# A change to a kernel

A Trainium2 kernel in Tile for eight cores. Each change is traced through the code before it is run; then its result is given, and at the end why.

## The inputs

From the reference program:

~~~python
D_MODEL = 1024
BATCH = 1
SEQ = 1024
DEPTH = 2
GRID_W = 64
CTX_LEN = 256
N_MIXERS = 3
N_HEADS = 16
N_KV_HEADS = 4
HEAD_DIM = D_MODEL // N_HEADS
Q_PER_KV = N_HEADS // N_KV_HEADS
QKV_DIM = (N_HEADS + 2 * N_KV_HEADS) * HEAD_DIM
ATTN_SCALE = HEAD_DIM ** -0.5
ROPE_THETA = 10000.0
BLOCK_Q = 128
WINDOW = 128
NA_WIN_H = 8
NA_WIN_W = 16
N_GROUPS = 4
EXPERTS_PER_GROUP = 8
N_EXPERTS = N_GROUPS * EXPERTS_PER_GROUP
TOP_K_IN_GROUP = 2
EXPERT_HIDDEN = D_MODEL // 2
MOE_BLOCK = 128
NORM_EPS = 1e-6
NEG_INF = -1e30
N_A_LAYERS = (DEPTH + N_MIXERS - 1) // N_MIXERS
N_B_LAYERS = (DEPTH + N_MIXERS - 2) // N_MIXERS
N_C_LAYERS = DEPTH // N_MIXERS
kernel_name = 'hybrid_dit_window_dense_natten_hmoe'
_drawn_inputs = setup_float32
def setup_float32(seed: int = 0) -> dict:
    key = jax.random.key(0)
    ks = jax.random.split(key, 24)
    def nrm(k, shape, s):
        return jax.random.normal(k, shape, jnp.float32) * s
    d, f, hd = D_MODEL, EXPERT_HIDDEN, N_HEADS * HEAD_DIM
    return {
        'x': nrm(ks[0], (BATCH, SEQ, d), 1.0),
        'c': nrm(ks[1], (BATCH, d), 1.0),
        'ctx': nrm(ks[2], (BATCH, CTX_LEN, d), 1.0),
        'c_ctx': nrm(ks[3], (d,), 1.0),
        'w_ada': nrm(ks[4], (DEPTH, d, 6 * d), 0.5 * d ** -0.5),
        'b_ada': nrm(ks[5], (DEPTH, 6 * d), 0.02),
        'g_attn': 1.0 + nrm(ks[6], (DEPTH, d), 0.05),
        'w_qkv': nrm(ks[7], (DEPTH, d, QKV_DIM), d ** -0.5),
        'w_o': nrm(ks[8], (DEPTH, hd, d), hd ** -0.5),
        'sink_a': nrm(ks[9], (N_A_LAYERS, N_HEADS), 1.0),
        'gq_b': 1.0 + nrm(ks[10], (N_B_LAYERS, HEAD_DIM), 0.05),
        'gk_b': 1.0 + nrm(ks[11], (N_B_LAYERS, HEAD_DIM), 0.05),
        'rpb_c': nrm(ks[12], (N_C_LAYERS, N_HEADS, 2 * NA_WIN_H - 1, 2 * NA_WIN_W - 1), 0.5),
        'g_ffn': 1.0 + nrm(ks[13], (DEPTH, d), 0.05),
        'w_group': nrm(ks[14], (DEPTH, d, N_GROUPS), d ** -0.5),
        'b_group': nrm(ks[15], (DEPTH, N_GROUPS), 0.01),
        'w_router': nrm(ks[16], (DEPTH, d, N_EXPERTS), d ** -0.5),
        'b_router': nrm(ks[17], (DEPTH, N_EXPERTS), 0.01),
        'w_gate': nrm(ks[18], (DEPTH, N_EXPERTS, d, f), d ** -0.5),
        'w_up': nrm(ks[19], (DEPTH, N_EXPERTS, d, f), d ** -0.5),
        'w_down': nrm(ks[20], (DEPTH, N_EXPERTS, f, d), f ** -0.5),
        'g_final': 1.0 + nrm(ks[21], (d,), 0.05),
    }
def setup_float32(seed=0):
    import zlib
    import numpy as np
    out = dict(_drawn_inputs(seed))
    spreads = {}
    factors = {'g_attn': 6.578,
     'sink_a': 8.0,
     'gq_b': 8.0,
     'gk_b': 8.0,
     'b_group': 8.0,
     'b_router': 6.091}
    for name, (base, spread) in spreads.items():
        noise = np.random.default_rng([zlib.crc32(name.encode()), seed]).standard_normal(out[name].shape)
        drawn = base * np.exp(spread * noise) if base else spread * noise
        out[name] = __import__('jax').numpy.asarray(drawn.astype(out[name].dtype))
    for name, factor in factors.items():
        out[name] = (out[name] * factor).astype(out[name].dtype)
    return out
def setup_inputs():
    return {k: jnp.asarray(v).astype(jnp.bfloat16) for k, v in setup_float32(0).items()}
~~~

## The kernel

This version passes the check below. Parts that the changes do not touch are left out, as marked.

~~~python
import numpy as np
import concourse.bass as bass
import concourse.tile as tile
from concourse import mybir
from concourse.mybir import ActivationFunctionType as AF, AluOpType as ALU, AxisListType as AX
dt = mybir.dt
BF, F16, F32, I32, U32 = dt.bfloat16, dt.float16, dt.float32, dt.int32, dt.uint32
RG = [list(range(8))]
CORES = ("core_a", "core_b", "hbm")
EPS = 1e-6
def input_shard_spec():
    return {
# ... lines 13 to 34 left out
        for half in range(2):
# ... lines 36 to 52 left out
def kernel(tc, ins, outs):
# ... lines 54 to 60 left out
    V, S, G, T = nc.vector, nc.scalar, nc.gpsimd, nc.tensor
    def bc(ap, n):
        return ap.unsqueeze(len(ap.shape)).broadcast_to([*ap.shape, n])
    def bcm(ap, n):
        return ap.unsqueeze(1).broadcast_to([ap.shape[0], n, *ap.shape[1:]])
# ... lines 66 to 69 left out
    P = es.enter_context(tc.sbuf_pool(name="P", bufs=1))
    PS = es.enter_context(tc.psum_pool(name="PS", bufs=1))
    DR = es.enter_context(tc.tile_pool(name="DR", bufs=1, space=bass.MemoryType.DRAM))
    def psA(name="psA", dtype=F32):
        return PS.tile([128, 512 if dtype == F32 else 1024], dtype, name=name, tag="A", bufs=3)
    def psB(name="psB", dtype=F32):
        return PS.tile([128, 512 if dtype == F32 else 1024], dtype, name=name, tag="B", bufs=3)
    def psC(name="psC", dtype=F32):
        return PS.tile([128, 512 if dtype == F32 else 1024], dtype, name=name, tag="C", bufs=2)
# ... lines 79 to 81 left out
    ident16 = P.tile([128, 128], F16, name="ident16")
    V.tensor_copy(ident16[:], identf[:])
    identb = P.tile([128, 128], BF, name="identb")
# ... lines 85 to 89 left out
    ones16 = P.tile([128, 128], F16, name="ones16")
# ... lines 91 to 100 left out
    iota_f = P.tile([128, 128], F32, name="iota_f")
    G.iota(iota_f[:], pattern=[[1, 128]], base=0, channel_multiplier=0, allow_small_or_imprecise_dtypes=True)
    iota16 = P.tile([128, 128], F16, name="iota16")
    V.tensor_copy(iota16[:], iota_f[:])
    pcol = P.tile([128, 1], F32, name="pcol")
# ... lines 106 to 110 left out
    rowsA = P.tile([44, 128], BF, name="rowsA")
    rowsB = P.tile([26, 128], BF, name="rowsB")
    dma = nc.sync.dma_start
    WE = P.tile([128, 5, 12288], BF, name="WE")
    wada = WE[:, 4].rearrange("p (l k f) -> p l k f", l=2, k=8)
# ... lines 116 to 119 left out
    xT = P.tile([128, 8, 160], F32, name="xT")
    modT = P.tile([128, 2, 48, 2], F32, name="modT")
    vecs = P.tile([128, 72], F32, name="vecs")
    GA = P.tile([128, 2, 2, 8, 2], F32, name="GA")
    gfin = vecs[:, 60:68]
    cosin = P.tile([128, 2, 128], F32, name="cosin")
    masks = P.tile([128, 4, 128], BF, name="masks")
    sinkb = P.tile([128, 16], BF, name="sinkb")
# ... lines 128 to 134 stand in the diff
    vdc = [DR.tile([256, 256], F16, name=f"vdc{l}") for l in range(2)]
    NTs = [1280, 1024]
    hfds = [DR.tile([NTs[l] + 128, 1024], BF, name=f"hfd{l}") for l in range(2)]
    d2s = [DR.tile([NTs[l] + 128, 1024], BF, name=f"d2_{l}") for l in range(2)]
# ... lines 139 to 145 left out
    def load_wo(l):
        w = ins["w_o"][l].rearrange("(k p) f -> p k f", p=128)
        for a in (0, 4):
            dma(out=wo_v[:, a:a + 4], in_=w[:, a:a + 4])
    def load_expert(l, e):
        dma(out=WE[:, e, 0:4096].rearrange("p (k f) -> p k f", k=8), in_=ins["w_gate"][l, e].rearrange("(k p) f -> p k f", p=128))
        dma(out=WE[:, e, 4096:8192].rearrange("p (k f) -> p k f", k=8), in_=ins["w_up"][l, e].rearrange("(k p) f -> p k f", p=128))
        dma(out=WE[:, e, 8192:12288].rearrange("p (k f) -> p k f", k=4), in_=ins["w_down"][l, e].rearrange("(k p) f -> p k f", p=128))
    def zero_fill(l):
# ... lines 155 to 160 stand in the diff
        dma(out=rowsA[0:8, :], in_=ins["c"][0].rearrange("(a b) -> a b", b=128))
# ... lines 162 to 172 stand in the diff
        dma(out=rowsB[16:24, :], in_=ins["g_final"][:].rearrange("(a b) -> a b", b=128))
        for hh in range(2):
            dma(out=rowsB[24:25, hh * 64:hh * 64 + 64], in_=ins["gq_b"][:, :])
            dma(out=rowsB[25:26, hh * 64:hh * 64 + 64], in_=ins["gk_b"][:, :])
        load_wqkv(0, 1)
        dma(out=masks[:], in_=mk_d[bass.ds(pid, 1)].rearrange("a p c t -> (a p) c t"))
        dma(out=wada[:, 1], in_=wad[1])
        for s in (0, 9):
            dma(out=kdl[s], in_=zt[:, 0:512].bitcast(F16))
            dma(out=vdl[s], in_=zt[:, 0:256].bitcast(F16))
# ... lines 183 to 219 stand in the diff
        V.tensor_copy(xT[:, :, 0:128], pt[:].rearrange("p (k t) -> p k t", t=128))
        pt2 = psC("pt_c", BF)
# ... lines 222 to 233 stand in the diff
        S.activation(ms[:, 0:n], ss[:, 0:n], AF.Ln, bias=epsc[:, 0:1], scale=1.0 / 1024)
        rs = W.tile([128, 160], F32, name="rs", tag="rs")
        S.activation(rs[:, 0:n], ms[:, 0:n], AF.Exp, scale=-0.5)
        return rs
    def norm_mod(W, l, j, n, out32, out16, dtype=BF):
# ... lines 239 to 241 left out
        dst = out16 if out32 is None else out32
        for hf in range(2):
            ks = slice(4 * hf, 4 * hf + 4)
# ... lines 245 to 254 left out
    def attention(l, after_kv):
        W = es2.enter_context(tc.sbuf_pool(name=f"AT{l}", bufs=1, reuse_waits="tile"))
        nT = 160
        e1 = ExitStack()
        W1 = e1.enter_context(tc.sbuf_pool(name=f"A1{l}", bufs=1, reuse_waits="tile"))
        wqkv = wq[l]
        hh16 = W1.tile([128, 8, 160], F16, name="hh16")
        if l == 0:
# ... lines 263 to 265 left out
            for hf in range(2):
                ks = slice(4 * hf, 4 * hf + 4)
# ... lines 268 to 317 left out
        if l == 0:
# ... lines 319 to 332 left out
            with tc.collective(replica_groups=RG, shared_outs=[kdl[:], kdc[:], vdl[:], vdc[0][:]], sems=1) as cc:
                (r,) = cc.sems
                inc = cc.remote_dma_broadcast_einops(kdl[1:9], kls[:].rearrange("p g t -> p (g t)"), remote_sem=r, repeat="R p f -> S R p f")
                inc += cc.remote_dma_broadcast_einops(kdc[:], kcs[:].rearrange("p g t -> p (g t)"), remote_sem=r, repeat="R p f -> S R p f")
                inc += cc.remote_dma_broadcast_einops(vdl[1:9], vsend[:, 0, :], remote_sem=r, repeat="R p f -> S R p f")
                inc += cc.remote_dma_broadcast_einops(vdc[0][:].rearrange("(r p) f -> r p f", p=32), vsend[0:32, 1, :], remote_sem=r, repeat="R p f -> S R p f")
                cc.wait_inc(r, inc, acquire=[kdl[:], kdc[:], vdl[:], vdc[0][:]])
            nkb = 5
            vt = W.tile([128, nkb, 4, 65], F16, name="vt")
# ... lines 342 to 345 left out
            K1c = W.tile([128, 4, 256], F16, name="K1c")
            K2c = W.tile([128, 4, 256], F16, name="K2c")
# ... lines 348 to 356 left out
        else:
# ... lines 358 to 366 left out
            nkb = 10
            vt = W.tile([128, nkb, 4, 65], F16, name="vt")
            G.memset(vt[:, :, :, 64:65], 1.0)
            proj_v()
            with tc.collective(replica_groups=RG, shared_outs=[kdst, vt[:, 0:8, :, 0:64], vdc[1][:]], sems=1) as cc:
                (r,) = cc.sems
                inc = cc.remote_dma_broadcast_einops(kdst.rearrange("p r g t -> p r (g t)"), ksend[:].rearrange("p g t -> p (g t)"), remote_sem=r, repeat="R p f -> S p R f")
                inc += cc.remote_dma_broadcast_einops(vdc[1][:].rearrange("(r p) f -> r p f", p=32), vsend[0:32, 1, :], remote_sem=r, repeat="R p f -> S R p f")
                inc += cc.remote_dma_broadcast_einops(vt[:, 0:8, :, 0:64], vsend[:, 0, :].rearrange("p (g d) -> p g d", d=64), remote_sem=r, repeat="R p g d -> S p R g d")
                cc.wait_inc(r, inc, acquire=[kdst, vt[:, 0:8, :, 0:64], vdc[1][:]])
        for j in range(2):
            dma(out=vt[:, nkb - 2 + j, :, 0:64], in_=vdc[l][j * 128:(j + 1) * 128, :].rearrange("p (g d) -> p g d", d=64))
        for grp in groups[1:]:
# ... lines 380 to 385 stand in the diff
            QP1 = W.tile([128, 16, 128], F16, name="QP1")
            QC1 = W.tile([128, 16, 32], F16, name="QC1")
            QC2 = W.tile([128, 16, 32], F16, name="QC2")
            Q2 = W.tile([128, 16, 128], F16, name="Q2")
            QP2 = W.tile([128, 16, 128], F16, name="QP2")
# ... lines 391 to 401 left out
        else:
            Q1 = W.tile([128, 16, 128], F16, name="Q1_1")
            QP1 = W.tile([128, 16, 128], F16, name="QP1_1")
# ... lines 405 to 410 left out
            kc1 = W.tile([128, 4, 256], F16, name="kc1")
            V.tensor_copy(kc1[:].rearrange("p g (r t) -> p g r t", t=32), kall[:, :, :, 128:160].rearrange("p r g t -> p g r t"))
        e1.close()
        W = es2.enter_context(tc.sbuf_pool(name=f"A2{l}", bufs=1, reuse_waits="tile"))
# ... lines 415 to 473 stand in the diff
                    ks = slice((kb - 3) * 128, (kb - 2) * 128)
                    k1 = K1[:, kb, g, :] if lat else K1c[:, g, ks]
                    k2 = K2[:, kb, g, :] if lat else K2c[:, g, ks]
                    T.matmul(st[:], k1, (Q1 if lat else QP1)[:, gs, :], start=True, stop=False)
# ... lines 478 to 485 left out
            op = psC("op")
            o3 = op[:, 0:260].rearrange("p (h d) -> p h d", d=65)
            for hh in range(4):
                for kb in range(nkb):
# ... lines 490 to 536 stand in the diff
            y3 = yp[:, 0:480].rearrange("p (c t) -> p c t", t=160)
            for m in ms_:
                for k in range(8):
                    T.matmul(y3[:, m - m0, 0:nq], wo_v[:, k, m * 128:(m + 1) * 128], oT[:, k, 0:nq], start=k == 0, stop=k == 7)
            for m in ms_:
# ... lines 542 to 548 stand in the diff
        NT = 8 * nT
        C = 10 if l == 0 else 8
        segs = [(0, 128), (128, 160)][:TT]
        hfd, d2 = hfds[l], d2s[l]
# ... lines 553 to 558 stand in the diff
            for k in range(8):
                T.transpose(tp[0:b - a, k * 128:(k + 1) * 128], hb[:, k, a:b], identb[:])
            V.tensor_copy(htok[0:b - a, t, 0:512], tp[0:b - a, 0:512])
            S.activation(htok[0:b - a, t, 512:1024], tp[0:b - a, 512:1024], AF.Copy)
        with tc.collective(replica_groups=RG, shared_outs=[hfd[0:NT]], sems=1) as cc:
            (r,) = cc.sems
            inc = cc.remote_dma_broadcast_einops(hfd[0:1024].rearrange("(r p) f -> r p f", p=128), htok[:, 0, :], remote_sem=r, repeat="R p f -> S R p f")
            if TT == 2:
                inc += cc.remote_dma_broadcast_einops(hfd[1024:1280].rearrange("(r p) f -> r p f", p=32), htok[0:32, 1, :], remote_sem=r, repeat="R p f -> S R p f")
            cc.wait_inc(r, inc, acquire=[hfd[0:NT]])
        L = W.tile([128, TT, 36], F32, name="L")
        V.memset(L[:], 0.0)
        lp = psC("lp")
# ... lines 572 to 578 stand in the diff
            return W.tile(shape, dtype, name=name)
        m4 = wt([128, TT], "m4")
        V.tensor_reduce(m4[:], L[:, :, 0:4], AX.X, ALU.max)
# ... lines 582 to 611 left out
        gs = W.tile([128, C, 4], F32, name="gs")
        gc = W.tile([32, 8, 4], F32, name="gc")
        with tc.collective(replica_groups=RG, shared_outs=[gs[:, 0:8]] + [gc[:]] * (TT - 1), sems=1) as cc:
            (r,) = cc.sems
            inc = cc.remote_dma_broadcast_einops(gs[:, 0:8], gw[:, 0, :], remote_sem=r, rearrange="R p (S e) -> S p R e", sizes={"e": 4})
            if TT == 2:
                inc += cc.remote_dma_broadcast_einops(gc[:], gw[0:32, 1, :], remote_sem=r, rearrange="R p (S e) -> S p R e", sizes={"e": 4})
            cc.wait_inc(r, inc, acquire=[gs[:, 0:8]] + [gc[:]] * (TT - 1))
# ... lines 620 to 627 left out
        for c in range(C - 1):
            T.matmul(p3[:, c + 1:C, :], ones16[0:128, 0:128], bcm(M16[:, c, :], C - 1 - c), start=False, stop=c == C - 2)
        cp = psC("cp")
        for c in range(C):
# ... lines 632 to 654 stand in the diff
        pos = wt([128, C, 4], "pos")
        V.tensor_copy(pos[:], p3)
        far = wt([128, C, 4], "far")
        V.tensor_scalar(far[:], M16[:], -5000.0, 5000.0, op0=ALU.mult, op1=ALU.add)
        pst = wt([128, C, 4], "pst")
        V.tensor_tensor(pst[:], pos[:], far[:], op=ALU.add)
# ... lines 661 to 667 stand in the diff
        V.tensor_scalar(lowm[:], pst[:], 128.0, 10000.0, op0=ALU.is_lt, op1=ALU.mult)
        V.tensor_tensor(pov[:], pov[:], lowm[:], op=ALU.add)
# ... lines 670 to 685 stand in the diff
            lt = u([128, 5], "lt")
            V.memset(lt[:, 4:5], 0.0)
            V.memset(lt[:, 0:1], 1.0)
            V.tensor_scalar(lt[:, 1:4], ob[:, 1:4], bsc, None, op0=ALU.is_le)
            V.tensor_tensor(sel[:], lt[:, 0:4], lt[:, 1:5], op=ALU.subtract)
            pr = u([128, C, 4], "pr")
            pf = u([128, C], "pf")
            V.tensor_tensor(pr[:], pov[:], bcm(sel[:], C), op=ALU.mult)
# ... lines 694 to 776 stand in the diff
            ffn(lookup_float(bcur[:], WBk, "x"), er, WBk)
            V.tensor_scalar(bcur[:], bcur[:], 1.0, None, op0=ALU.add)
        eb.close()
        W = es2.enter_context(tc.sbuf_pool(name=f"MC{l}", bufs=1, reuse_waits="tile"))
        rc = W.tile([128, TT, 8, 1024], BF, name="rc")
        rcs = [rc[0:b - a, t] for t, (a, b) in enumerate(segs)]
        with tc.collective(replica_groups=RG, shared_outs=rcs, sems=1) as cc:
            (r,) = cc.sems
            inc = 0
            for t, (a, b) in enumerate(segs):
                src = d2[8 * a:8 * b].rearrange("(s p) f -> s p f", p=b - a)
                inc += cc.remote_dma_broadcast_einops(rcs[t], src, remote_sem=r, rearrange="R S p f -> S p R f")
            cc.wait_inc(r, inc, acquire=rcs)
        for m0 in (0, 3, 6):
            ms_ = range(m0, min(m0 + 3, 8))
            yp = psB("yc")
            y3 = yp[:, 0:480].rearrange("p (c t) -> p c t", t=160)
            for m in ms_:
                for t, (a, b) in enumerate(segs):
                    for s in range(8):
                        T.matmul(y3[:, m - m0, a:b], rc[0:b - a, t, s, m * 128:(m + 1) * 128], identb[0:b - a, 0:b - a], start=s == 0, stop=s == 7)
            for m in ms_:
# ... lines 799 to 816 stand in the diff
                load_expert(l, e)
            zero_fill(l)
        attention(l, after_kv)
# ... lines 820 to 826 left out
    with tc.sbuf_pool(name="FIN", bufs=1, reuse_waits="tile") as W:
# ... lines 828 to 830 left out
        hb = W.tile([128, 8, 128], BF, name="hbfin")
        V.tensor_tensor(hb[:], h[:], bc(gfin, 128), op=ALU.mult)
        tp = psC("tp_f", BF)
# ... lines 834 to 838 left out
        with tc.collective(replica_groups=RG, shared_outs=[fa[:]], sems=1) as cc:
            (r,) = cc.sems
            inc = cc.remote_dma_broadcast_einops(fa[:], fo[:], remote_sem=r, repeat="R p f -> S p R f")
            cc.wait_inc(r, inc, acquire=[fa[:]])
        dma(out=out[0].rearrange("(r p) f -> p r f", p=128), in_=fa[:])
    es.close()
~~~

## The check

Each version is built for the chip and then run in the instruction-level simulator with its race detector on. The run must end, and the outputs must be finite and agree with the reference within bounds. A version can fail by a data race, a semaphore race, a deadlock, NaN or inf, wrong values, a read of memory that it has not written, or a refusal by the build. The simulator fills memory that was never written with NaN and refuses most reads of bytes that still belong to an earlier tile. Tile gives a tile its slot at its first write; tiles of one tag take their slots in the order in which the code first writes them, while other ready work may be reordered; a deadlock over slots is found when the kernel is built.

## Change 1, to the kernel above

~~~diff
--- before.py
+++ after.py
@@ -128,7 +128,6 @@
     sinkc = P.tile([128, 4], BF, name="sinkc")
     rbias = P.tile([128, 2, 36], BF, name="rbias")
     wr = P.tile([128, 2, 8, 36], BF, name="wr")
-    wrf = P.tile([128, 2, 8, 36], F32, name="wrf")
     kdl = DR.tile([10, 128, 512], F16, name="kdl")
     kdc = DR.tile([8, 128, 128], F16, name="kdc")
     vdl = DR.tile([10, 128, 256], F16, name="vdl")
@@ -155,6 +154,34 @@
         NT = NTs[l]
         dma(out=hfds[l][NT:NT + 128, :], in_=zt[:])
         dma(out=d2s[l][:].rearrange("(a p) f -> p a f", p=128), in_=bcm(zt[:], (NT + 128) // 128))
+    def lnexp_after(inst):
+        with tc.issue_after(inst.ins):
+            S.preload_act_table_set("natural_log_exp_and_others")
+    silh = P.tile([128, 8, 4], F16, name="silh")
+    def mod_part(l):
+        mps = psA("mps")
+        mp4 = mps[:, 0:24].rearrange("p (m f) -> p m f", f=4)
+        for m in range(6):
+            for k in range(8):
+                T.matmul(mp4[:, m, :], wada[:, l, k, m * 128:(m + 1) * 128], silh[:, k, :], start=k == 0, stop=k == 7)
+        msum = P.tile([128, 6, 4], F32, name=f"msum{l}")
+        V.tensor_copy(msum[:], mp4)
+        msend = P.tile([128, 6, 2], F32, name=f"msend{l}")
+        V.tensor_tensor(msend[:], msum[:, :, 0:2], msum[:, :, 2:4], op=ALU.add)
+        V.tensor_tensor(msend[:], msend[:], bc(vecs[:, 16 + 6 * l:22 + 6 * l], 2), op=ALU.add)
+        with tc.collective(replica_groups=RG, shared_outs=[modT[:, l]], sems=1) as cc:
+            (r,) = cc.sems
+            inc = cc.remote_dma_broadcast_einops(modT[:, l].rearrange("p (r m) t -> p r (m t)", r=8), msend[:].rearrange("p a b -> p (a b)"), remote_sem=r, repeat="R p f -> S p R f")
+            cc.wait_inc(r, inc, acquire=[modT[:, l]])
+        V.scalar_tensor_tensor(GA[:, l, 0], modT[:, l, 8:16, :], 1.0, bc(vecs[:, 28 + 8 * l:36 + 8 * l], 2), op0=ALU.add, op1=ALU.mult)
+    def mod_rest():
+        mod_part(1)
+        load_wo(0)
+        pt = psC("pt_rowsB", BF)
+        T.transpose(pt[:, 0:26], rowsB[:], identb[0:26, 0:26])
+        V.tensor_copy(vecs[:, 44:70], pt[:, 0:26])
+        for l in range(2):
+            V.scalar_tensor_tensor(GA[:, l, 1], modT[:, l, 32:40, :], 1.0, bc(vecs[:, 44 + 8 * l:52 + 8 * l], 2), op0=ALU.add, op1=ALU.mult)
     with tc.sbuf_pool(name="ADA", bufs=1) as pa:
         xtok = pa.tile([128, 1024], BF, name="xtok")
         ctok = pa.tile([32, 1024], BF, name="ctok")
@@ -162,11 +189,11 @@
         dma(out=rowsA[8:16, :], in_=ins["c_ctx"][:].rearrange("(a b) -> a b", b=128))
         dma(out=rowsA[16:28, :], in_=ins["b_ada"][:].rearrange("l (a b) -> (l a) b", b=128))
         dma(out=rowsA[28:44, :], in_=ins["g_attn"][:].rearrange("l (a b) -> (l a) b", b=128))
+        dma(out=xtok[:], in_=ins["x"][0])
+        dma(out=ctok[:], in_=ins["ctx"][0])
         wad = [ins["w_ada"][l].rearrange("(k p) f -> p k f", p=128) for l in range(2)]
         for a in (0, 4):
             dma(out=wada[:, 0, a:a + 4], in_=wad[0][:, a:a + 4])
-        dma(out=xtok[:], in_=ins["x"][0])
-        dma(out=ctok[:], in_=ins["ctx"][0])
         load_wqkv(0, 0)
         dma(out=cosin[:], in_=cs_d[bass.ds(pid, 1)].rearrange("a p c t -> (a p) c t"))
         dma(out=rowsB[0:16, :], in_=ins["g_ffn"][:].rearrange("l (a b) -> (l a) b", b=128))
@@ -183,37 +210,6 @@
         dma(out=sinkb[:], in_=rowb(ins["sink_a"][0:1, :], 128))
         for hh in range(4):
             dma(out=sinkc[hh * 32:hh * 32 + 32, :], in_=rowb(ins["sink_a"][0:1, :].rearrange("a (g h) -> a g h", h=4)[:, :, hh], 32))
-        pt = psC("pt_rows", BF)
-        T.transpose(pt[:, 0:44], rowsA[:], identb[0:44, 0:44])
-        V.tensor_copy(vecs[:, 0:44], pt[:, 0:44])
-        sil = pa.tile([128, 16], F32, name="sil")
-        S.activation(sil[:], vecs[:, 0:16], AF.Silu)
-        silh = pa.tile([128, 8, 4], F16, name="silh")
-        s3 = sil[:].rearrange("p (t k) -> p k t", t=2)
-        V.tensor_copy(silh[:, :, 0:2], s3)
-        V.tensor_tensor(silh[:, :, 2:4], s3, silh[:, :, 0:2], op=ALU.subtract)
-        for l in range(2):
-            mps = psA("mps")
-            mp4 = mps[:, 0:24].rearrange("p (m f) -> p m f", f=4)
-            for m in range(6):
-                for k in range(8):
-                    T.matmul(mp4[:, m, :], wada[:, l, k, m * 128:(m + 1) * 128], silh[:, k, :], start=k == 0, stop=k == 7)
-            msum = pa.tile([128, 6, 4], F32, name=f"msum{l}")
-            V.tensor_copy(msum[:], mp4)
-            msend = pa.tile([128, 6, 2], F32, name=f"msend{l}")
-            V.tensor_tensor(msend[:], msum[:, :, 0:2], msum[:, :, 2:4], op=ALU.add)
-            V.tensor_tensor(msend[:], msend[:], bc(vecs[:, 16 + 6 * l:22 + 6 * l], 2), op=ALU.add)
-            with tc.collective(replica_groups=RG, shared_outs=[modT[:, l]], sems=1) as cc:
-                (r,) = cc.sems
-                inc = cc.remote_dma_broadcast_einops(modT[:, l].rearrange("p (r m) t -> p r (m t)", r=8), msend[:].rearrange("p a b -> p (a b)"), remote_sem=r, repeat="R p f -> S p R f")
-                cc.wait_inc(r, inc, acquire=[modT[:, l]])
-            V.scalar_tensor_tensor(GA[:, l, 0], modT[:, l, 8:16, :], 1.0, bc(vecs[:, 28 + 8 * l:36 + 8 * l], 2), op0=ALU.add, op1=ALU.mult)
-        load_wo(0)
-        pt = psC("pt_rowsB", BF)
-        T.transpose(pt[:, 0:26], rowsB[:], identb[0:26, 0:26])
-        V.tensor_copy(vecs[:, 44:70], pt[:, 0:26])
-        for l in range(2):
-            V.scalar_tensor_tensor(GA[:, l, 1], modT[:, l, 32:40, :], 1.0, bc(vecs[:, 44 + 8 * l:52 + 8 * l], 2), op0=ALU.add, op1=ALU.mult)
         pt = psC("pt_x", BF)
         for k in range(8):
             T.transpose(pt[:, k * 128:(k + 1) * 128], xtok[:, k * 128:(k + 1) * 128], identb[:])
@@ -222,12 +218,23 @@
         for k in range(8):
             T.transpose(pt2[:, k * 32:(k + 1) * 32], ctok[:, k * 128:(k + 1) * 128], identb[0:32, 0:32])
         V.tensor_copy(xT[:, :, 128:160], pt2[:, 0:256].rearrange("p (k t) -> p k t", t=32))
+        pt = psC("pt_rows", BF)
+        T.transpose(pt[:, 0:44], rowsA[:], identb[0:44, 0:44])
+        V.tensor_copy(vecs[:, 0:44], pt[:, 0:44])
+        sil = pa.tile([128, 16], F32, name="sil")
+        lnexp_after(S.activation(sil[:], vecs[:, 0:16], AF.Silu))
+        s3 = sil[:].rearrange("p (t k) -> p k t", t=2)
+        V.tensor_copy(silh[:, :, 0:2], s3)
+        V.tensor_tensor(silh[:, :, 2:4], s3, silh[:, :, 0:2], op=ALU.subtract)
+        mod_part(0)
     def rstd_of(W, n, dtype=BF):
         sq = W.tile([128, 8, 160], dtype, name="sq", tag="sq")
         on = onesf if dtype is F32 else onesb
         ss = psC("ss")
         for a, b in ((0, 3), (3, 6), (6, 8)):
-            S.activation(sq[:, a:b, 0:n], xT[:, a:b, 0:n], AF.Square)
+            si = S.activation(sq[:, a:b, 0:n], xT[:, a:b, 0:n], AF.Square)
+            if a == 0:
+                lnexp_after(si)
             for k in range(a, b):
                 T.matmul(ss[:, 0:n], on[:], sq[:, k, 0:n], start=k == 0, stop=k == 7)
         ms = W.tile([128, 160], F32, name="ms", tag="ms")
@@ -380,6 +387,9 @@
             proj(grp)
             rope(grp[0], len(grp))
         after_kv()
+        if l == 0:
+            V.tensor_scalar(gqk[:, 0:1], vecs[:, 68:69], 0.125, None, op0=ALU.mult)
+            V.tensor_copy(gqk[:, 1:2], vecs[:, 69:70])
         nq = 160 if l == 0 else 128
         if l == 0:
             Q1 = W.tile([128, 16, 128], F16, name="Q1")
@@ -415,59 +425,57 @@
         osb = W.tile([128, 16, 64], F16, name="osb")
         oT = W.tile([128, 8, 160], F16, name="oT")
         nm_all = W.tile([128, 16], F16, name="nm_all")
-        def push_rows(nm, ncol, dsts):
-            D = W.tile([128, 4, 128], F16, name="D", tag="D", bufs=2)
-            V.tensor_tensor(D[:, 0:ncol, :], bcm(ident16[:], ncol), bc(nm, 128), op=ALU.mult)
+        mxs = W.tile([128, 16, 3], F32, name="mxs")
+        if l == 0:
+            esk = W.tile([128, 16], F32, name="esk")
+            V.tensor_copy(mxs[:, :, 2], sinkb[:])
+        def push_rows(cols, n, dsts):
             rp = psA("rp")
-            T.matmul(rp[:, 0:ncol * 128], ones16[:], D[:, 0:ncol, :].rearrange("p a b -> p (a b)"), start=True, stop=True)
+            for i, c in enumerate(cols):
+                T.matmul(rp[:, i * 128:(i + 1) * 128], c.broadcast_to([128, 128]), ident16[:], start=True, stop=True)
             for dst, eng in dsts:
+                src_ = rp[64:65, 0:n].rearrange("p (a b) -> p a b", b=dst.shape[2])
                 if eng is S:
-                    S.activation(dst, rp[64:65, 0:ncol * 128].rearrange("p (a b) -> p a b", b=dst.shape[2]), AF.Copy)
+                    S.activation(dst, src_, AF.Copy)
                 else:
-                    V.tensor_copy(dst, rp[64:65, 0:ncol * 128].rearrange("p (a b) -> p a b", b=dst.shape[2]))
-        for g in range(4):
-            mx = W.tile([128, 4, 4], F32, name="mx", tag="mx", bufs=2)
-            if l == 0:
-                for hh in range(4):
-                    hd = 4 * g + hh
+                    V.tensor_copy(dst, src_)
+        def scores_max(g):
+            gs = slice(4 * g, 4 * g + 4)
+            for hh in range(4):
+                hd = 4 * g + hh
+                if l == 0:
                     sp = psA("sp_lat")
                     T.matmul(sp[:, 0:384], Q1[:, hd, :], K1[:, :, g, :], start=True, stop=False)
                     T.matmul(sp[:, 0:128], identb[:], masks[:, 0, :], start=False, stop=False)
                     T.matmul(sp[:, 256:384], identb[:], masks[:, 1, :], start=False, stop=True)
-                    V.tensor_reduce(mx[:, 0, hh:hh + 1], sp[:, 0:384], AX.X, ALU.max)
-                for h2 in range(2):
-                    sp = psA("sp_ctx")
-                    for hh in range(2):
-                        T.matmul(sp[:, hh * 256:hh * 256 + 256], QP1[:, 4 * g + 2 * h2 + hh, 0:128], K1c[:, g, :], start=True, stop=True)
-                    V.tensor_reduce(mx[:, 1, 2 * h2:2 * h2 + 2], sp[:].rearrange("p (h k) -> p h k", k=256), AX.X, ALU.max)
-                V.tensor_tensor(mx[:, 0], mx[:, 0], mx[:, 1], op=ALU.max)
-                V.tensor_tensor(mx[:, 0], mx[:, 0], sinkb[:, 4 * g:4 * g + 4], op=ALU.max)
-            else:
-                for hh in range(4):
-                    hd = 4 * g + hh
+                    V.tensor_reduce(mxs[:, hd, 0:1], sp[:, 0:384], AX.X, ALU.max)
+                else:
                     for b in range(2):
                         sp = psA("sp")
                         T.matmul(sp[:], Q1[:, hd, :], kall[:, 4 * b:4 * b + 4, g, 0:128], start=True, stop=True)
-                        V.tensor_reduce(mx[:, b, hh:hh + 1], sp[:], AX.X, ALU.max)
-                for h2 in range(2):
-                    sp = psA("sp")
-                    for hh in range(2):
-                        T.matmul(sp[:, hh * 256:hh * 256 + 256], QP1[:, 4 * g + 2 * h2 + hh, :], kc1[:, g, :], start=True, stop=True)
-                    V.tensor_reduce(mx[:, 2, 2 * h2:2 * h2 + 2], sp[:].rearrange("p (h k) -> p h k", k=256), AX.X, ALU.max)
-                V.tensor_tensor(mx[:, 0], mx[:, 0], mx[:, 1], op=ALU.max)
-                V.tensor_tensor(mx[:, 0], mx[:, 0], mx[:, 2], op=ALU.max)
-            nm = nm_all[:, 4 * g:4 * g + 4]
-            V.tensor_scalar(nm, mx[:, 0], -1.0, None, op0=ALU.mult)
+                        V.tensor_reduce(mxs[:, hd, b:b + 1], sp[:], AX.X, ALU.max)
+            kc_ = K1c if l == 0 else kc1
+            for h2 in range(2):
+                sp = psA("sp_ctx")
+                hd = 4 * g + 2 * h2
+                for hh in range(2):
+                    T.matmul(sp[:, hh * 256:hh * 256 + 256], QP1[:, hd + hh, 0:128], kc_[:, g, :], start=True, stop=True)
+                V.tensor_reduce(mxs[:, hd:hd + 2, 1 + l], sp[:].rearrange("p (h k) -> p h k", k=256), AX.X, ALU.max)
+            nm = nm_all[:, gs]
+            V.tensor_reduce(nm, mxs[:, gs, :], AX.X, ALU.max)
+            V.tensor_scalar(nm, nm, -1.0, None, op0=ALU.mult)
+            cols = [nm_all[:, 4 * g + i:4 * g + i + 1] for i in range(4)]
+            if l == 0:
+                push_rows(cols, 512, [(Q2[64:65, gs, :], S), (QP2[64:65, gs, 0:128], S)])
+                V.tensor_tensor(esk[:, gs], sinkb[:, gs], nm, op=ALU.add)
+                S.activation(esk[:, gs], esk[:, gs], AF.Exp)
+            else:
+                push_rows(cols, 512, [(Q1[64:65, gs, :], S), (QP1[64:65, gs, :], V)])
+        def attend(g):
             gs = slice(4 * g, 4 * g + 4)
-            if l == 0:
-                push_rows(nm, 4, [(Q2[64:65, gs, :], S), (QP2[64:65, gs, 0:128], V)])
-                esk = W.tile([128, 4], F32, name="esk", tag="esk", bufs=2)
-                V.tensor_tensor(esk[:], sinkb[:, gs], nm, op=ALU.add)
-                S.activation(esk[:], esk[:], AF.Exp)
-            else:
-                push_rows(nm, 4, [(Q1[64:65, gs, :], S), (QP1[64:65, gs, :], V)])
             pT = W.tile([128, nkb, 512], F16, name="pT", tag="pT", bufs=2)
-            for kb in range(nkb):
+            order = range(nkb) if l == 1 else (1, 0, 2, 3, 4)
+            for kb in order:
                 st = psB("st")
                 if l == 0:
                     lat = kb < 3
@@ -490,47 +498,70 @@
                     T.matmul(o3[:, hh, :], pT[:, kb, hh * 128:hh * 128 + 128], vt[:, kb, g, :], start=kb == 0, stop=kb == nkb - 1)
             den = W.tile([128, 4], F32, name="den", tag="den", bufs=2)
             if l == 0:
-                V.tensor_tensor(den[:], o3[:, :, 64], esk[:], op=ALU.add)
+                V.tensor_tensor(den[:], o3[:, :, 64], esk[:, gs], op=ALU.add)
                 V.reciprocal(den[:], den[:])
             else:
                 V.reciprocal(den[:], o3[:, :, 64])
             V.tensor_tensor(osb[:, gs, :], o3[:, :, 0:64], bc(den[:], 64), op=ALU.mult)
-            if l == 0:
+            tp = psC("tp_o", F16)
+            for c in range(2):
+                hd = 4 * g + 2 * c
+                T.transpose(tp[:, c * 128:(c + 1) * 128], osb[:, hd:hd + 2, :].rearrange("p h d -> p (h d)"), ident16[:])
+            S.activation(oT[:, 2 * g:2 * g + 2, 0:128], tp[:, 0:256].rearrange("p (c t) -> p c t", t=128), AF.Copy)
+        def ctx_max():
+            mc = W.tile([128, 4], F32, name="mc")
+            for gp in range(2):
                 sp = psA("sp_cc")
-                T.matmul(sp[:, 0:256], QC1[:, gs, :], K1c[:, g, :], start=True, stop=True)
-                mc = W.tile([128, 1], F32, name="mc", tag="mc", bufs=2)
-                V.tensor_reduce(mc[:], sp[:, 0:256], AX.X, ALU.max)
-                V.tensor_tensor(mc[:], mc[:], sinkc[:, g:g + 1], op=ALU.max)
-                nmc = W.tile([128, 1], F16, name="nmc", tag="nmc", bufs=2)
-                V.tensor_scalar(nmc[:], mc[:], -1.0, None, op0=ALU.mult)
-                push_rows(nmc[:], 1, [(QC2[64:65, gs, :], V)])
-                ec = W.tile([128, 1], F32, name="ec", tag="ec", bufs=2)
-                V.tensor_tensor(ec[:], sinkc[:, g:g + 1], nmc[:], op=ALU.add)
-                S.activation(ec[:], ec[:], AF.Exp)
+                for j in range(2):
+                    g = 2 * gp + j
+                    T.matmul(sp[:, j * 256:j * 256 + 256], QC1[:, 4 * g:4 * g + 4, :], K1c[:, g, :], start=True, stop=True)
+                V.tensor_reduce(mc[:, 2 * gp:2 * gp + 2], sp[:].rearrange("p (h k) -> p h k", k=256), AX.X, ALU.max)
+            V.tensor_tensor(mc[:], mc[:], sinkc[:], op=ALU.max)
+            nmc = W.tile([128, 4], F16, name="nmc")
+            V.tensor_scalar(nmc[:], mc[:], -1.0, None, op0=ALU.mult)
+            push_rows([nmc[:, g:g + 1] for g in range(4)], 512, [(QC2[64:65, :, :], S)])
+            ec = W.tile([128, 4], F32, name="ec")
+            V.tensor_tensor(ec[:], sinkc[:], nmc[:], op=ALU.add)
+            S.activation(ec[:], ec[:], AF.Exp)
+            return ec
+        def ctx_attend(ec):
+            pc = W.tile([128, 2, 512], F16, name="pc")
+            for gp in range(2):
                 st = psB("st_c")
+                for j2 in range(2):
+                    g = 2 * gp + j2
+                    for j in range(2):
+                        ks = slice(j * 128, 128 + j * 128)
+                        o = st[:, (2 * j2 + j) * 128:(2 * j2 + j) * 128 + 128]
+                        T.matmul(o, K1c[:, g, ks], QC1[:, 4 * g:4 * g + 4, :], start=True, stop=False)
+                        T.matmul(o, K2c[:, g, ks], QC2[:, 4 * g:4 * g + 4, :], start=False, stop=True)
+                S.activation(pc[:, gp, :], st[:], AF.Exp)
+            op = psC("op_c")
+            o3 = op[:, 0:260].rearrange("p (h d) -> p h d", d=65)
+            for g in range(4):
                 for j in range(2):
-                    ks = slice(j * 128, 128 + j * 128)
-                    T.matmul(st[:, j * 128:j * 128 + 128], K1c[:, g, ks], QC1[:, gs, :], start=True, stop=False)
-                    T.matmul(st[:, j * 128:j * 128 + 128], K2c[:, g, ks], QC2[:, gs, :], start=False, stop=True)
-                pc = W.tile([128, 256], F16, name="pc", tag="pc", bufs=2)
-                S.activation(pc[:], st[:, 0:256], AF.Exp)
-                op = psC("op_c")
-                for j in range(2):
-                    T.matmul(op[:, 0:65], pc[:, j * 128:j * 128 + 128], vt[:, 3 + j, g, :], start=j == 0, stop=j == 1)
-                dc = W.tile([128, 1], F32, name="dc", tag="dc", bufs=2)
-                V.tensor_tensor(dc[:], op[:, 64:65], ec[:], op=ALU.add)
-                V.reciprocal(dc[:], dc[:])
-                oc = W.tile([128, 64], F16, name="oc", tag="oc", bufs=2)
-                V.tensor_scalar(oc[:], op[:, 0:64], dc[:], None, op0=ALU.mult)
-                tp = psC("tp_c", F16)
-                T.transpose(tp[0:64, 0:128], oc[:], ident16[:])
-                t4 = tp[0:64, 0:128].rearrange("p (c h t) -> p c h t", h=2, t=32)
-                for half in range(2):
-                    V.tensor_copy(oT[half * 64:half * 64 + 64, 2 * g:2 * g + 2, 128:160], t4[:, :, half, :])
-        tp = psC("tp_o", F16)
-        for c in range(8):
-            T.transpose(tp[:, c * 128:(c + 1) * 128], osb[:, 2 * c:2 * c + 2, :].rearrange("p h d -> p (h d)"), ident16[:])
-        V.tensor_copy(oT[:, :, 0:128], tp[:].rearrange("p (c t) -> p c t", t=128))
+                    a = (2 * (g % 2) + j) * 128
+                    T.matmul(o3[:, g, :], pc[:, g // 2, a:a + 128], vt[:, 3 + j, g, :], start=j == 0, stop=j == 1)
+            dc = W.tile([128, 4], F32, name="dc")
+            V.tensor_tensor(dc[:], o3[:, :, 64], ec[:], op=ALU.add)
+            V.reciprocal(dc[:], dc[:])
+            oc = W.tile([128, 4, 64], F16, name="oc")
+            V.tensor_tensor(oc[:], o3[:, :, 0:64], bc(dc[:], 64), op=ALU.mult)
+            tp = psC("tp_c", F16)
+            for g in range(4):
+                T.transpose(tp[0:64, g * 128:(g + 1) * 128], oc[:, g, :], ident16[:])
+            t4 = tp[0:64, 0:512].rearrange("p (c h t) -> p c h t", h=2, t=32)
+            for half in range(2):
+                V.tensor_copy(oT[half * 64:half * 64 + 64, :, 128:160], t4[:, :, half, :])
+        scores_max(0)
+        if l == 0:
+            ec = ctx_max()
+        for g in range(4):
+            if g < 3:
+                scores_max(g + 1)
+            attend(g)
+            if g == 0 and l == 0:
+                ctx_attend(ec)
         for m0 in (0, 3, 6):
             ms_ = range(m0, min(m0 + 3, 8))
             yp = psB("yp")
@@ -542,7 +573,9 @@
                 for a, b, w in [(0, 128, 0)] + ([(128, 160, 1)] if l == 0 else []):
                     V.scalar_tensor_tensor(xT[:, m, a:b], y3[:, m - m0, a:b], modT[:, l, 16 + m, w:w + 1], xT[:, m, a:b], op0=ALU.mult, op1=ALU.add)
     def moe(l):
-        NFL = 2
+        NFL, FS = 2, 64
+        NU = 18
+        NB = 80
         W = es2.enter_context(tc.sbuf_pool(name=f"MO{l}", bufs=1, reuse_waits="tile"))
         TT = 2 if l == 0 else 1
         nT = 160 if l == 0 else 128
@@ -553,6 +586,10 @@
         h = W.tile([128, 8, 160], F32, name="h32")
         hb = W.tile([128, 8, 160], BF, name="hb")
         norm_mod(W, l, 1, nT, h, hb)
+        hl = W.tile([128, 8, 160], BF, name="hl")
+        for hf in range(2):
+            ks = slice(4 * hf, 4 * hf + 4)
+            (V if hf else G).tensor_tensor(hl[:, ks, 0:nT], h[:, ks, 0:nT], hb[:, ks, 0:nT], op=ALU.subtract)
         htok = W.tile([128, TT, 1024], BF, name="htok")
         for t, (a, b) in enumerate(segs):
             tp = psC("tp_h", BF)
@@ -572,7 +609,9 @@
         l3 = lp[:, 0:72].rearrange("p (t f) -> p t f", f=36)
         for t, (a, b) in enumerate(segs):
             for k in range(8):
-                T.matmul(l3[0:b - a, t, :], h[:, k, a:b], wrf[:, l, k, :], start=k == 0, stop=k == 7)
+                T.matmul(l3[0:b - a, t, :], hb[:, k, a:b], wr[:, l, k, :], start=k == 0, stop=False)
+            for k in range(8):
+                T.matmul(l3[0:b - a, t, :], hl[:, k, a:b], wr[:, l, k, :], start=False, stop=k == 7)
             V.tensor_tensor(L[0:b - a, t, :], l3[0:b - a, t, :], rbias[0:b - a, l, :], op=ALU.add)
         TP = 128
         def wt(shape, name, dtype=F32):
@@ -632,23 +671,23 @@
             T.matmul(cp[:, 0:4], ones16[0:128, :], M16[:, c, :], start=c == 0, stop=c == C - 1)
         cnt = wt([128, 4], "cnt")
         V.tensor_copy(cnt[:], cp[:, 0:4])
-        thr = wt([128, 10], "thr")
-        V.tensor_scalar(thr[:], iota_f[:, 1:11], 128.0, None, op0=ALU.mult)
-        ovc = wt([128, 4, 10], "ovc")
-        V.tensor_tensor(ovc[:], bc(cnt[:], 10), bcm(thr[:], 4), op=ALU.is_gt)
+        thr = wt([128, NU], "thr")
+        V.tensor_scalar(thr[:], iota_f[:, 0:NU], float(FS), 128.0, op0=ALU.mult, op1=ALU.add)
+        ovc = wt([128, 4, NU], "ovc")
+        V.tensor_tensor(ovc[:], bc(cnt[:], NU), bcm(thr[:], 4), op=ALU.is_gt)
         ov = wt([128, 4], "ov")
         V.tensor_reduce(ov[:], ovc[:], AX.X, ALU.add)
         ob = wt([128, 5], "ob")
         V.memset(ob[:, 0:1], 0.0)
         for e in range(4):
             V.tensor_tensor(ob[:, e + 1:e + 2], ob[:, e:e + 1], ov[:, e:e + 1], op=ALU.add)
-        tabs = wt([128, 3, 32], "tabs")
-        tab = wt([128, 32], "tab")
+        tabs = wt([128, 3, NB], "tabs")
+        tab = wt([128, NB], "tab")
         for e in range(3):
-            V.tensor_scalar(tabs[:, e], iota_f[:, 0:32], ob[:, e + 1:e + 2], None, op0=ALU.is_ge)
+            V.tensor_scalar(tabs[:, e], iota_f[:, 0:NB], ob[:, e + 1:e + 2], None, op0=ALU.is_ge)
         V.tensor_tensor(tab[:], tabs[:, 0], tabs[:, 1], op=ALU.add)
         V.tensor_tensor(tab[:], tab[:], tabs[:, 2], op=ALU.add)
-        tabi = wt([128, 32], "tabi", I32)
+        tabi = wt([128, NB], "tabi", I32)
         V.tensor_copy(tabi[:], tab[:])
         novi = wt([128, 1], "novi", I32)
         V.tensor_scalar(novi[:], ob[:, 4:5], float(NFL), 0.0, op0=ALU.subtract, op1=ALU.max)
@@ -661,7 +700,7 @@
         ps16 = wt([128, C, 4], "ps16", F16)
         V.tensor_scalar(ps16[:], pst[:], 2000.0, None, op0=ALU.min)
         ob128 = wt([128, 4], "ob128")
-        V.tensor_scalar(ob128[:], ob[:, 0:4], 128.0, -128.0, op0=ALU.mult, op1=ALU.add)
+        V.tensor_scalar(ob128[:], ob[:, 0:4], float(FS), -128.0, op0=ALU.mult, op1=ALU.add)
         pov = wt([128, C, 4], "pov")
         V.tensor_tensor(pov[:], pst[:], bcm(ob128[0:128], C), op=ALU.add)
         lowm = wt([128, C, 4], "lowm")
@@ -670,16 +709,15 @@
         tw = wt([128, C, 4, 4], "tw", F16)
         idf = wt([128, C], "idf")
         G.iota(idf[:], pattern=[[128, C]], base=-NT, channel_multiplier=1, allow_small_or_imprecise_dtypes=True)
-        G.tensor_copy(tw[:, :, :, 0], bc(idf[:], 4))
+        V.tensor_tensor(tw[:, :, :, 0], bc(idf[:], 4), pos[:], op=ALU.subtract)
         V.tensor_copy(tw[:, :, :, 1], gs[:])
         V.tensor_tensor(tw[:, :, :, 2], gs[:], tw[:, :, :, 1], op=ALU.subtract)
-        G.memset(tw[:, :, :, 3], 1.0)
         bcur = wt([128, 1], "bcur")
         G.memset(bcur[:], 0.0)
         def lookup_static(e, U, nm):
             oh = U.tile([128, C, 128], F16, name="oh", tag="oh", bufs=2)
             V.tensor_tensor(oh[:], bc(ps16[:, :, e], 128), bcm(iota16[:], C), op=ALU.is_equal)
-            return slots(oh, lambda c: tw[:, c, e, :], U, nm)
+            return slots(oh, lambda c: tw[:, c, e, 0:3], U, nm)
         def lookup_float(bsc, U, nm):
             u = lambda shape, name, d=F32: U.tile(shape, d, name=name, tag=name)
             sel = u([128, 4], "sel")
@@ -694,83 +732,81 @@
             V.tensor_reduce(pf[:], pr[:], AX.X, ALU.add)
             b128 = u([128, 1], "b128")
             if isinstance(bsc, float):
-                V.memset(b128[:], bsc * 128.0)
+                V.memset(b128[:], bsc * FS)
             else:
-                V.tensor_scalar(b128[:], bsc, 128.0, None, op0=ALU.mult)
+                V.tensor_scalar(b128[:], bsc, float(FS), None, op0=ALU.mult)
             p16 = u([128, C], "p16", F16)
             V.tensor_scalar(p16[:], pf[:], b128[:], 2000.0, op0=ALU.subtract, op1=ALU.min)
             wf = u([128, C], "wf")
             V.tensor_tensor(pr[:], gs[:], bcm(sel[:], C), op=ALU.mult)
             V.tensor_reduce(wf[:], pr[:], AX.X, ALU.add)
             tf = u([128, C, 4], "tf", F16)
-            V.tensor_copy(tf[:], tw[:, :, 0, :])
+            V.tensor_tensor(tf[:, :, 0], idf[:], p16[:], op=ALU.subtract)
             V.tensor_copy(tf[:, :, 1], wf[:])
             V.tensor_tensor(tf[:, :, 2], wf[:], tf[:, :, 1], op=ALU.subtract)
-            oh = U.tile([128, C, 128], F16, name="oh", tag="oh", bufs=2)
-            V.tensor_tensor(oh[:], bc(p16[:], 128), bcm(iota16[:], C), op=ALU.is_equal)
-            return slots(oh, lambda c: tf[:, c, :], U, nm)
-        def slots(oh, twc, U, nm):
-            ip = psC("ip")
+            oh = U.tile([128, C, FS], F16, name="ohf", tag="ohf")
+            V.tensor_tensor(oh[:], bc(p16[:], FS), bcm(iota16[:, 0:FS], C), op=ALU.is_equal)
+            return slots(oh, lambda c: tf[:, c, 0:3], U, nm, FS)
+        slot_id = wt([128, 1], "slot_id")
+        V.tensor_scalar(slot_id[:], pcol[:], float(NT), None, op0=ALU.add)
+        def slots(oh, twc, U, nm, n=128):
+            ip = psB("ip")
             for c in range(C):
-                T.matmul(ip[:, 0:4], oh[:, c, :], twc(c), start=c == 0, stop=c == C - 1)
-            iw = U.tile([128, 4], F32, name="iw", tag="iw" + nm)
-            V.tensor_copy(iw[:], ip[:, 0:4])
-            ix = U.tile([128, 3], F32, name="ix", tag="ix" + nm)
-            V.tensor_scalar(ix[:, 0:1], iw[:, 3:4], -1.0, 1.0, op0=ALU.mult, op1=ALU.add)
-            V.scalar_tensor_tensor(ix[:, 1:2], ix[:, 0:1], pcol[:], iw[:, 0:1], op0=ALU.mult, op1=ALU.add)
+                T.matmul(ip[0:n, 0:3], oh[:, c, 0:n], twc(c), start=c == 0, stop=c == C - 1)
             iu = U.tile([128, 1], U32, name="iu", tag="iu" + nm)
-            V.tensor_scalar(iu[:], ix[:, 1:2], float(NT), None, op0=ALU.add)
-            V.tensor_tensor(ix[:, 2:3], iw[:, 1:2], iw[:, 2:3], op=ALU.add)
+            V.tensor_scalar(iu[0:n], ip[0:n, 0:1], slot_id[0:n], None, op0=ALU.add)
+            ix = U.tile([128, 1], F32, name="ix", tag="ix" + nm)
+            V.tensor_reduce(ix[0:n], ip[0:n, 1:3], AX.X, ALU.add)
             xg = U.tile([128, 1024], BF, name="xg", tag="xg" + nm)
-            G.indirect_dma_start(out=xg[:], out_offset=None, in_=hfd[:], in_offset=bass.IndirectOffsetOnAxis(ap=iu[:, 0:1], axis=0))
-            return iu, ix, xg
+            G.indirect_dma_start(out=xg[0:n], out_offset=None, in_=hfd[:], in_offset=bass.IndirectOffsetOnAxis(ap=iu[0:n, 0:1], axis=0))
+            return iu, ix, xg, n
         def ffn(st, ereg, U):
-            iu, ix, xg = st
+            iu, ix, xg, n = st
             tp = psC("tp_x", BF)
             for k in range(8):
-                T.transpose(tp[:, k * 128:(k + 1) * 128], xg[:, k * 128:(k + 1) * 128], identb[:])
-            xe = U.tile([128, 8, 128], BF, name="xe", tag="xe", bufs=2)
-            xf = xe[:].rearrange("p k s -> p (k s)")
-            V.tensor_copy(xf[:, 0:512], tp[:, 0:512])
-            S.activation(xf[:, 512:1024], tp[:, 512:1024], AF.Copy)
+                T.transpose(tp[:, k * n:(k + 1) * n], xg[0:n, k * 128:(k + 1) * 128], identb[0:n, 0:n])
+            xe = U.tile([128, 1024], BF, name="xe", tag="xe", bufs=2)
+            V.tensor_copy(xe[:, 0:4 * n], tp[:, 0:4 * n])
+            S.activation(xe[:, 4 * n:8 * n], tp[:, 4 * n:8 * n], AF.Copy)
             if isinstance(ereg, int):
                 wv = WE[:, ereg]
             else:
                 wv = WE[:, 0:4][:, bass.ds(ereg, 1)].rearrange("p a f -> p (a f)")
             gp = psA("gp")
             up = psB("up")
-            for m in range(4):
-                for k in range(8):
-                    T.matmul(gp[:, m * 128:(m + 1) * 128], wv[:, k * 512 + m * 128:k * 512 + m * 128 + 128], xe[:, k, :], start=k == 0, stop=k == 7)
-            for m in range(4):
-                for k in range(8):
-                    T.matmul(up[:, m * 128:(m + 1) * 128], wv[:, 4096 + k * 512 + m * 128:4096 + k * 512 + m * 128 + 128], xe[:, k, :], start=k == 0, stop=k == 7)
+            for ps, base in ((gp, 0), (up, 4096)):
+                for m in range(4):
+                    for k in range(8):
+                        o = base + k * 512 + m * 128
+                        T.matmul(ps[:, m * n:(m + 1) * n], wv[:, o:o + 128], xe[:, k * n:(k + 1) * n], start=k == 0, stop=k == 7)
             sg = U.tile([128, 512], F32, name="sg", tag="sg", bufs=2)
-            S.activation(sg[:], gp[:], AF.Silu)
-            hid = U.tile([128, 4, 128], BF, name="hid", tag="hid", bufs=2)
-            V.tensor_tensor(hid[:].rearrange("p m s -> p (m s)"), up[:], sg[:], op=ALU.mult)
+            S.activation(sg[:, 0:4 * n], gp[:, 0:4 * n], AF.Silu)
+            hid = U.tile([128, 512], BF, name="hid", tag="hid", bufs=2)
+            V.tensor_tensor(hid[:, 0:4 * n], up[:, 0:4 * n], sg[:, 0:4 * n], op=ALU.mult)
             ys = U.tile([128, 1024], BF, name="ys", tag="ys", bufs=2)
-            for n in range(2):
-                yp = (psA if n == 0 else psB)("yd")
+            for half in range(2):
+                yp = (psA if half == 0 else psB)("yd")
                 for m in range(4):
-                    T.matmul(yp[:], hid[:, m, :], wv[:, 8192 + m * 1024 + n * 512:8192 + m * 1024 + n * 512 + 512], start=m == 0, stop=m == 3)
-                if n == 0:
-                    S.activation(ys[:, 0:512], yp[:], AF.Copy, scale=ix[:, 2:3])
+                    o = 8192 + m * 1024 + half * 512
+                    T.matmul(yp[0:n, :], hid[:, m * n:(m + 1) * n], wv[:, o:o + 512], start=m == 0, stop=m == 3)
+                if half == 0:
+                    S.activation(ys[0:n, 0:512], yp[0:n, :], AF.Copy, scale=ix[0:n])
                 else:
-                    V.tensor_scalar(ys[:, 512:1024], yp[:], ix[:, 2:3], None, op0=ALU.mult)
-            G.indirect_dma_start(out=d2[:], out_offset=bass.IndirectOffsetOnAxis(ap=iu[:, 0:1], axis=0), in_=ys[:], in_offset=None, compute_op=ALU.add)
+                    V.tensor_scalar(ys[0:n, 512:1024], yp[0:n, :], ix[0:n], None, op0=ALU.mult)
+            G.indirect_dma_start(out=d2[:], out_offset=bass.IndirectOffsetOnAxis(ap=iu[0:n, 0:1], axis=0), in_=ys[0:n], in_offset=None, compute_op=ALU.add)
         eb = ExitStack()
         WBk = eb.enter_context(tc.sbuf_pool(name=f"MB{l}", bufs=1, reuse_waits="tile"))
         sts = [lookup_static(e, WBk, f"s{e}") for e in range(4)]
+        ffn(sts[0], 0, WBk)
         fl = []
         for b in range(NFL):
             er = T.value_load(tabi[0:1, b:b + 1], min_val=0, max_val=3)
             fl.append((lookup_float(float(b), WBk, f"f{b}"), er))
-        for e in range(4):
+        for e in range(1, 4):
             ffn(sts[e], e, WBk)
         for st, er in fl:
             ffn(st, er, WBk)
-        nov = nc.values_load(novi[0:1, 0:1], min_val=0, max_val=20)
+        nov = nc.values_load(novi[0:1, 0:1], min_val=0, max_val=72)
         V.memset(bcur[:], float(NFL))
         with tc.For_i(0, nov, 1) as it:
             er = T.value_load(tabi[0:1, bass.ds(it + NFL, 1)], min_val=0, max_val=3)
@@ -799,18 +835,16 @@
                 for a, b, w in [(0, 128, 0)] + ([(128, 160, 1)] if l == 0 else []):
                     V.scalar_tensor_tensor(xT[:, m, a:b], y3[:, m - m0, a:b], modT[:, l, 40 + m, w:w + 1], xT[:, m, a:b], op0=ALU.mult, op1=ALU.add)
     gqk = P.tile([128, 2], F32, name="gqk")
-    V.tensor_scalar(gqk[:, 0:1], vecs[:, 68:69], 0.125, None, op0=ALU.mult)
-    V.tensor_copy(gqk[:, 1:2], vecs[:, 69:70])
     for l in range(2):
         es2 = ExitStack()
         def after_kv():
             if l == 0:
+                mod_rest()
                 for lw in range(2):
                     dma(out=rbias[:, lw, 0:4], in_=rowb(ins["b_group"][lw:lw + 1, :], 128))
                     dma(out=rbias[:, lw, 4:36], in_=rowb(ins["b_router"][lw:lw + 1, :], 128))
                     dma(out=wr[:, lw, :, 0:4], in_=ins["w_group"][lw].rearrange("(k p) f -> p k f", p=128))
                     dma(out=wr[:, lw, :, 4:36], in_=ins["w_router"][lw].rearrange("(k p) f -> p k f", p=128))
-                G.tensor_copy(wrf[:], wr[:])
             else:
                 load_wo(1)
             for e in range(4):
~~~

### Trace

1. Hunks in order.
- `wrf` goes (2304 B per partition).
- `lnexp_after`, `silh` in P, `mod_part`, `mod_rest` are new; tags A and C, `modT`, `GA`, `vecs`, `wada`.
- ADA: the DMA order moves; pt_x and pt_c precede pt_rows; only `mod_part(0)` stays.
- `rstd_of` preloads a table.
- `gqk` is written after `after_kv()` of layer 0.
- Attention: `push_rows` by a broadcast column, `mxs`, `esk` of 16 columns, `scores_max`/`attend`, context groups batched, `kb` order, `tp_o` per group.
- MoE: `FS=64`, `NU=18`, `NB=80`; router by `hb`+`hl`; `tw` column 0; `slots` in tag B with height n; `ffn` with n.
- `after_kv` calls `mod_rest()`.

2. Moved modulation: does anything read its results too early? Layer 0's first norm needs `GA[:, 0, 0]` and `modT[:, 0]`; `mod_part(0)` writes both, with `vecs` 16:22 and 28:36 out of the 0:44 already transposed. `mod_part(1)` reads `vecs` 22:28 and 36:44, also in 0:44. `vecs[:, 44:70]` now arrives in `mod_rest`. Its readers are `GA[:, l, 1]` (next lines), `gqk` (68, 69) and `gfin` (end). `gqk` is written after `after_kv()` returns, and the tile is bound before the layer loop. The printed reason to expect no layer 0 reader is that `gq_b` has `N_B_LAYERS` = 1 row, for the second mixer; the rope lines are left out.

3. `wada` is `WE[:, 4]`, 2·8·768 = 12288 elements, the whole slice. Can something overwrite layer 1's half before `mod_part(1)`? `load_wo(0)` follows `mod_part(1)` in the code, and `load_expert` uses slices 0 to 3 and comes after `mod_rest()`. Where `wo_v` and `wq` lie is left out; if `wo_v` is in slice 4, Tile sees matmul reads before DMA writes. `silh`, `msum`, `msend` moved from `pa` to P, so the closed ADA pool is not touched by `mod_part(1)`. `rowsB` was in P already.

4. The new collective stands inside attention. Could cores meet it in different orders? Every core runs the same code, the K/V collective first and this one after; `acquire=[modT[:, l]]` precedes the `GA` read. Tags A and C are taken in code order and each tile is drained by V copies that need no later tile.

5. Tables. Silu is followed by a preload tied to it by `issue_after`; the first Square likewise. Ln and Exp share the `natural_log_exp_and_others` set, as the Trainium skill's ScalarE page states, and cheap functions such as Copy are in every set. A preload changes time only.

6. `push_rows`: stationary `c.broadcast_to([128, 128])`, moving `ident16`. out[m, n] = sum over k of c[k]·ident[k, n] = c[n], so row 64 holds the column transposed. Both operands are F16 on 128 partitions, the stationary step is 0. Four start matmuls fill columns 0:512 of one bank: does the second clear the first? The PSUM page says first_mm clears bits and not data; each group is a single matmul, so nothing accumulates later. The destinations have 4·128 or, for QC2, 16·32 = 512 elements.

7. `mxs[:, gs, :]`: are all three columns written? l=0: 0 by the latent reduce, 1 by the context reduce (1+l), 2 by the `sinkb` copy. l=1: 0 and 1 by b, 2 by context. All written before the reduce. Output F16 from a max: a max does not accumulate, and the earlier code rounded the same maximum to F16 after negation. The value is thus unchanged. `esk[:, gs]` is written in `scores_max(g)`, read in `attend(g)`.

8. Pipelining: g=0 runs scores_max(0), ctx_max, scores_max(1), attend(0), ctx_attend; g=2 runs scores_max(3), attend(2); g=3 only attend(3). In l=1 row 64 of `Q1` for heads 4g..4g+3 is written by `push_rows` after that group's raw scores and never before them. Next group's heads are other columns. Tag A serves scores, B serves `st`, C `op` and `tp_o`; no tile of one tag is held while another of that tag must be opened beyond its buffers.

9. `order` (1,0,2,3,4): the `op` loop remains `range(nkb)` with start at kb 0 per hh, and each `st` is its own tile. The omitted lines between cannot be checked.

10. Context, g=3: gp=1, j2=1, j=1. `st` columns (2+1)·128 = 384:512; read back at a = (2·1+1)·128 = 384 of `pc[:, 1]`. Each region's pair finishes before the next start. `mc` column 3 comes from `sp` half 1 of gp 1 and meets `sinkc` column 3. `tp_c` column g·128+hh·32+t splits as c = 2g+hh//2, h = hh%2, which is head//2 and head%2. `oT[..., 128:160]` is thus full for all 8 chunks.

11. Router: `hl = h - hb`, BF; `wr` is the BF input itself, so hb·wr+hl·wr loses about 2^-17 relative. The sixteen matmuls form one group: start only at the first, stop at the last. G reads only SBUF. A flipped choice needs a near tie; small risk.

12. Overflow counts. `thr` = 128+64j, j 0..17, last 1216. cnt=1280 gives 18 = (1280-128)/64. cnt=129 gives 1, 128 gives 0. Four experts give at most 72; NB = 80 covers index it+2 ≤ 71, and max_val 72 covers 70. `iota_f` has 128 columns.

13. Token ids: `tw` column 0 = (token-NT)-pos. pos is a rank among earlier tokens, at most the token number, so values lie in [-1280, -1], exact in F16. Slot s matches pos = s, then `iu` = token-NT-s+NT+s = token. An empty slot gives NT+s, a dump row of the 128. Float: pov = pst-128+64·ob, minus 64b gives s in 0..63; tf = idf-p16 is at least -1343 for matches, exact. Unmatched values are finite and multiplied by 0. p16 above 2000 is clipped.

14. Unwritten bytes: `tw` and `tf` column 3 lost their writer; do readers remain? `tw[:, c, e, 0:3]` and `tf[:, c, 0:3]` skip it. With n=64, `iu`, `ix`, `xg`, `ys`, `tp`, `xe`, `hid` are all read as `0:n`, `0:4 * n` or `0:8 * n`, matching their writes. Operand shapes: transpose of xg[0:64, 128] to [128, 64] with identb[0:64, 0:64]; `yp[0:n]` from hid [128, 64]. Unit step, even length, so the 2-byte transpose lands properly.

15. `ip` in tag B is drained by V before `up` and `yd` need it; `ffn(sts[0])` ahead of the float lookups adds no hold, since `xg` tags differ. Scatter-adds into `d2` go through Tile's ordering as DRAM accesses, and repeated indices do not occur within one DMA.

16. Space: `hl` adds 2560 B and `tabs` 576 B while `wrf` gives back 2304 B; `D` (2048 B) goes and `pc` grows to 2048 B from 1024 B. The total cannot be formed.

17. No fault was found. The riskiest new access is the late `mod_part(1)` read of `wada[:, 1]`, closed by `mod_part(1)` standing before `load_wo(0)` with Tile tracking the slice. What stays open is space and the omitted lines. The forecast is a pass.

Verdict before the run: it passes the check (chance of passing: 83 in 100).

### Result

The version passed the check.

## Why change 1 passed

A near version read memory that it had not written, or went out of bounds:

~~~text
concourse.bass_interp.WorkerFailure: Worker process crashed during simulation: 1 (exit code 1), 2 (exit code 1), 3 (exit code 1), 4 (exit code 1), 5 (exit code 1), 6 (exit code 1), 7 (exit code 1), 8 (exit code 1)
Worker 1 raised RuntimeError: Attempt to read data for sbuf tensor tw_1448 (id: 127) accessed memory that's potentially conflicting with
- Q2_681 (line 399, id: 66)
(The other workers' errors are in this exception's `raised`, and on stderr.)
~~~

From that version to this one:

~~~diff
--- before.py
+++ after.py
@@ -718,5 +718,5 @@
             oh = U.tile([128, C, 128], F16, name="oh", tag="oh", bufs=2)
             V.tensor_tensor(oh[:], bc(ps16[:, :, e], 128), bcm(iota16[:], C), op=ALU.is_equal)
-            return slots(oh, lambda c: tw[:, c, e, :], U, nm)
+            return slots(oh, lambda c: tw[:, c, e, 0:3], U, nm)
         def lookup_float(bsc, U, nm):
             u = lambda shape, name, d=F32: U.tile(shape, d, name=name, tag=name)
@@ -747,5 +747,5 @@
             oh = U.tile([128, C, FS], F16, name="ohf", tag="ohf")
             V.tensor_tensor(oh[:], bc(p16[:], FS), bcm(iota16[:, 0:FS], C), op=ALU.is_equal)
-            return slots(oh, lambda c: tf[:, c, :], U, nm, FS)
+            return slots(oh, lambda c: tf[:, c, 0:3], U, nm, FS)
         slot_id = wt([128, 1], "slot_id")
         V.tensor_scalar(slot_id[:], pcol[:], float(NT), None, op0=ALU.add)
@@ -753,5 +753,5 @@
             ip = psB("ip")
             for c in range(C):
-                T.matmul(ip[0:n, 0:4], oh[:, c, 0:n], twc(c), start=c == 0, stop=c == C - 1)
+                T.matmul(ip[0:n, 0:3], oh[:, c, 0:n], twc(c), start=c == 0, stop=c == C - 1)
             iu = U.tile([128, 1], U32, name="iu", tag="iu" + nm)
             V.tensor_scalar(iu[0:n], ip[0:n, 0:1], slot_id[0:n], None, op0=ALU.add)
~~~

The easiest place to break was column 3 of `tw` and `tf`. The change deletes its writers: `G.memset(tw[:, :, :, 3], 1.0)` goes, and the whole-row `V.tensor_copy(tf[:], tw[:, :, 0, :])` gives way to a write of column 0 alone, beside the writes of columns 1 and 2 that were there before. Both tiles are still four wide (`tw` is `[128, C, 4, 4]`), so each row keeps one element that nobody fills.

What keeps it right is that every reader stops at column 2: `tw[:, c, e, 0:3]`, `tf[:, c, 0:3]` and `ip[0:n, 0:3]`. Then `iu` takes column 0 of `ip` and `ix` takes `ip[0:n, 1:3]`. The old use of column 3, a flag for an occupied slot, is replaced by `slot_id` together with `idf` minus position, so nothing needs it.

The near version differs only in those three places: it read `tw[:, c, e, :]` and `tf[:, c, :]` into `ip[0:n, 0:4]`. Its message names `tw_1448` against `Q2_681`. `tw` evidently lies on bytes that the attention's `Q2` used earlier, and the unfilled column still belonged to `Q2`. The deciding rule comes from the check's text and the message: most reads of bytes that still belong to an earlier tile are refused, and this one was. The `tf` half was likely at fault too, but the run stopped at `tw`.

The trace in hindsight. The forecast was right. Step 14 decided it: it asked who writes column 3 now and closed on `0:3`, the very lines by which the near version differs. False steps: none was found. Step 16 needs a recount where it says "`pc` grows to 2048 B from 1024 B": the old `pc` was `[128, 256]` F16 with `bufs=2`, so 2 times 512 B, and the growth stands only if both buffers are counted together. By the same count the removed `D` was 2 times 1024 B, so 2048 B holds, and the step stands. Steps 2, 3 and 9 leaned on left-out lines (the rope, the place of `wo_v` and the lines inside the `kb` loop). The result settles for the build and simulator the doubts about space and those lines; the chip is not run.

To carry over. When a change deletes the write of one column of a tile but keeps the tile's width, check that every reader's slice excludes that column, since an unfilled column can still belong to an earlier tile in the same bytes.
